# A change to a kernel

A Trainium2 kernel in raw Bass. Each change is traced through the code before it is run; then its result is given, and at the end why.

## The inputs

From the reference program:

~~~python
D_MODEL = 1024
BATCH = 1
SEQ = 512
DEPTH = 2
DEC_BATCH = 8
DEC_SEQ = 4
PAST_LEN = 4096
PAGE_SIZE = 128
N_MIXERS = 2
N_MLA_LAYERS = (DEPTH + 1) // 2
N_SWA_LAYERS = DEPTH // 2
RMS_EPS = 1e-6
ROPE_THETA = 10000.0
Q_BLOCK = 128
MLA_HEADS = 8
Q_LORA = 384
KV_LORA = 256
QK_NOPE = 128
QK_ROPE = 64
V_HEAD = 128
MLA_ROW = KV_LORA + QK_ROPE
MLA_SCALE = 1.0 / math.sqrt(QK_NOPE + QK_ROPE)
SWA_HEADS = 16
SWA_KV_HEADS = 4
SWA_GROUP = SWA_HEADS // SWA_KV_HEADS
SWA_HEAD_DIM = 64
WINDOW = 128
SWA_SCALE = 1.0 / math.sqrt(SWA_HEAD_DIM)
N_GROUPS = 4
EXPERTS_PER_GROUP = 8
N_EXPERTS = N_GROUPS * EXPERTS_PER_GROUP
TOP_K_IN_GROUP = 2
D_FF_EXPERT = 512
MOE_BLOCK = 128
kernel_name = 'hybrid_mla_swa_hmoe_step'
~~~

The reference program's inputs, by name, type and shape:

~~~text
x_prompt: float32 [1, 512, 1024]
x_sample: float32 [8, 4, 1024]
cache_mla: float32 [1, 320, 128, 320]
cache_swa_kv: float32 [1, 8, 128, 2, 4, 64]
page_table: int32 [8, 32]
norm_mix: float32 [2, 1024]
norm_ffn: float32 [2, 1024]
norm_final: float32 [1024]
mla_w_a: float32 [1, 1024, 704]
mla_q_norm: float32 [1, 384]
mla_wq_b: float32 [1, 384, 1536]
mla_kv_norm: float32 [1, 256]
mla_wkv_b: float32 [1, 256, 2048]
mla_wo: float32 [1, 1024, 1024]
swa_wqkv: float32 [1, 1024, 1536]
swa_bqkv: float32 [1, 1536]
swa_sinks: float32 [1, 16]
swa_wo: float32 [1, 1024, 1024]
swa_bo: float32 [1, 1024]
moe_w_group: float32 [2, 1024, 4]
moe_b_group: float32 [2, 4]
moe_w_expert: float32 [2, 1024, 32]
moe_b_expert: float32 [2, 32]
moe_w_gate: float32 [2, 32, 1024, 512]
moe_w_up: float32 [2, 32, 1024, 512]
moe_w_down: float32 [2, 32, 512, 1024]
~~~

## The kernel

This version passes the check below. Parts that the changes do not touch are left out, as marked.

~~~python
from contextlib import ExitStack
import concourse.bass as bass
from concourse import mybir
F32 = mybir.dt.float32
I32 = mybir.dt.int32
U32 = mybir.dt.uint32
ALU = mybir.AluOpType
ACT = mybir.ActivationFunctionType
X = mybir.AxisListType.X
XY = mybir.AxisListType.XY
P = 128
D = 1024
KD = D // P
SEQ, NB, NT = 512, 8, 4
NS = NB * NT
PT = SEQ // P
TILES = PT + 1
TOK = SEQ + NS
QL, CL, DR = 384, 256, 64
ROW = CL + DR
H, DN = 8, 128
PAIRS = H // 2
PAGES = 32
# ... lines 24 to 26 left out
MLA_SCALE = 1.0 / (DN + DR) ** 0.5
UNITS = H * PT
PIECES, BY_ACT, BY_DVE = 9, 4, 5
AT_STEP = ((0, 1), (2,), (3,), (4,), (5,), (6,), (7,), (8,))
SH, SKV, SD = 16, 4, 64
SG = SH // SKV
SUNITS = SH // 2
WIN = 128
SWA_SCALE = 1.0 / SD ** 0.5
# ... lines 36 to 52 left out
DMA = 16
# ... lines 54 to 60 left out
NORMED = (None, 0, None, TILES)
BACKS = (2, 2, 1)
# ... lines 63 to 69 stand in the diff
        list_ready lst_ready onehot_ready idx_ready hid_ready hidT_ready y1_ready y_added diag_ready
        keysT_ready qrep_dve y_ready zs_ready zp_ready zo_ready""",
    "scalar": """sumsq_ready root_ready hTa a_sq a_root cqT_ready q_act kv_act p_ready pT_m_ready oT_act
        wuk_act p_s_ready o_s_ready gexp_ready eexp_ready silu_ready y0_ready xeT_ready
        qrep_act pT_s_ready pTn_ready zpT_act""",
    "tensor": """hT_mm a_mm rowsT_mm q_mm swap_mm s_mm pT_mm o_mm oT_mm wuk_mm qlat_mm
        qk_mm new_mm pv_mm oc_mm oTs_mm wo_mm lg_mm rank_mm pre_mm
        listrow_mm idx_mm gu_mm ht_mm d_mm xt_mm
        qrep_mm pT_s_mm pTn_mm""",
# ... lines 79 to 131 left out
        self.mem, self.at, self.end = mem, start, end
    def take(self, *shape, dt=F32):
        n = 1
        for size in shape:
            n *= size
        v = self.mem[:, self.at:self.at + n]
        self.at += n
        assert self.at <= self.end, (self.at, self.end)
        if dt is not F32:
            v = v.bitcast(dt)
        if len(shape) == 2:
            v = v.rearrange("p (a b) -> p a b", a=shape[0])
        elif len(shape) == 3:
            v = v.rearrange("p (a b c) -> p a b c", a=shape[0], b=shape[1])
        elif len(shape) == 4:
            v = v.rearrange("p (a b c d) -> p a b c d", a=shape[0], b=shape[1], c=shape[2])
        return v
def build(nc, a, o):
    with ExitStack() as ctx:
        WORDS = 53120
        mem = ctx.enter_context(nc.sbuf_tensor("mem", [P, WORDS], F32))
        ps = ctx.enter_context(nc.psum_tensor("ps", [P, 8, 512], F32))
        sig = {}
# ... lines 155 to 162 left out
        def happened(name, k):
            return k + AHEAD + (LATER[name][1] if name in LATER else 0)
        def landed(name, k):
            base, before = LATER.get(name, (name, 0))
            return (k + before if base in POOLS else k + before + AHEAD) * DMA
# ... lines 168 to 181 left out
        before = keep.take(P)
# ... lines 183 to 214 left out
        over = Arena(mem, rest, rest + PAGES * ROW)
# ... lines 216 to 218 left out
        over = Arena(mem, rest, rest + PAGES * ROW)
        wo_m = over.take(KD, D)
        cqT = m.take(3, TOK)
        cT = m.take(2, TOK)
        krT = [m.take(TOK) for _ in range(2)]
        m.at = max(m.at, work)
# ... lines 225 to 234 left out
        qnS = m.take(H, NS)
        qrS = m.take(PAIRS, NS)
# ... lines 237 to 245 left out
        wqp = m.take(3, 2 * (DN + DR))
        wkp = m.take(2, 4 * DN)
        qraw = m.take(TOK)
        units_from = m.at
        p_m = [m.take(SEQ) for _ in range(2)]
        pT_m = [m.take(PT, P) for _ in range(2)]
        soft = [m.take(4) for _ in range(2)]
        odd_pair = pair_buffers()
        qr, qn, kn, v_m = zip(even_pair, odd_pair)
# ... lines 255 to 269 stand in the diff
        p_s = gain
        s = Arena(mem, rest + 2 * PAGES * ROW + 3 * TOK, work)
        o_s[0] = s.take(NB, CL)
# ... lines 273 to 278 stand in the diff
        dg = s.take(4, PARTS)
        over = Arena(mem, cq_at, cq_at + 2 * QL + CL + 2 * DR + QL)
# ... lines 281 to 287 stand in the diff
        rankm = r.take(TILES, FETCHES)
        code = r.take(2, TILES, FETCHES)
# ... lines 290 to 304 left out
        r.at = moe_end - 96 - P
# ... lines 306 to 318 left out
        for at in te_from:
# ... lines 320 to 359 left out
        over = Arena(mem, w.at - 2 * NB - 1 - (P + NB * NS) - 2 * NB * NS - 24 - KD * NS - 2 * D, moe_end)
        kbuf = over.take(NB, SKV * SD)
# ... lines 362 to 367 left out
            return x[0:n, cols(T * D + c0, c1 - c0)]
        def page_numbers(engine, b, j):
# ... lines 370 to 383 stand in the diff
        def _(sp):
            start_counts(sp, "sync")
# ... lines 386 to 396 left out
            wkv = a["mla_wkv_b"][0].rearrange("(k p) n -> p k n", p=P)
# ... lines 398 to 413 left out
            def load_pair(j):
                sp.wait_ge(sig["q_mm"], happened("q_mm", PIECES * j - 2))
                for hh in range(2):
                    head = (2 * j + hh) * (DN + DR)
                    sp.dma_start(wqp[:, :, hh * DN:(hh + 1) * DN], wq[:, :, head:head + DN]).then_inc(sig["wqp_in"], DMA)
                    sp.dma_start(wqp[:, :, 2 * DN + hh * DR:2 * DN + (hh + 1) * DR], wq[:, :, head + DN:head + DN + DR]
                                 ).then_inc(sig["wqp_in"], DMA)
                sp.wait_ge(sig["q_mm"], happened("q_mm", PIECES * j))
                sp.dma_start(wkp, wkv[:, :, j * 4 * DN:(j + 1) * 4 * DN]).then_inc(sig["wkp_in"], DMA)
# ... lines 423 to 427 left out
                sp.dma_start(rw[L][:, :, NG:], a["moe_w_expert"][L].rearrange("(p k) n -> p k n", k=KD)
                             ).then_inc(sig["rw_in"], DMA)
# ... lines 430 to 442 stand in the diff
            sp.wait_ge(sig["pv_mm"], happened("pv_mm", PARTS - 2))
            sp.dma_start(wo_m, a["mla_wo"][0].rearrange("(k p) n -> p k n", p=P)).then_inc(sig["wo_in"], DMA)
# ... lines 445 to 447 left out
            for k in range(2):
                sp.dma_start(wuv[:, k], wkv_heads[:, k, :, 1, :]).then_inc(sig["wkvb_in"], DMA)
            def experts(L):
# ... lines 451 to 507 left out
                sp.wait_ge(sig["moe_done"], happened("moe_done", L + 1))
# ... lines 509 to 523 left out
            sp.dma_start(out_s[:, 0:P - NT, :], cache[:, NT:P, :]).then_inc(sig["windows_out"], DMA)
# ... lines 525 to 530 left out
            for b in range(NB):
                for part, src in ((0, qkr[:, SH * SD:]), (1, vb[:, PT, :])):
                    sp.dma_start(out_s[b, P - NT:P, part * SKV * SD:(part + 1) * SKV * SD],
                                 src[b * NT:(b + 1) * NT, :]).then_inc(sig["windows_out"], DMA)
# ... lines 535 to 546 left out
        def _(g):
# ... lines 548 to 554 left out
            for dst, src in ((qgain, row(a["mla_q_norm"][0])), (kvgain, row(a["mla_kv_norm"][0])),
                             (cos_tok, a["c_cos_tok"]), (sin_tok, a["c_sin_tok"]), (causal[:, SEQ - P:], a["c_causal"]), (swap, a["c_swap"]), (cosT, a["c_cosT"]), (sinT, a["c_sinT"])):
                g.dma_start(dst, src).then_inc(sig["mlaconst_in"], DMA)
            def load_pages(b, par, first):
                with g.Fori(first, PAGES) as j:
                    page = g.value_load(ptab[0:1, bass.ds(b * PAGES + j, 1)], min_val=0, max_val=PHYS - 1)
                    g.dma_start(pages_flat[par][:, bass.ds(j * ROW, ROW)],
                                a["cache_mla"][0][bass.ds(page, 1)].rearrange("a p c -> p (a c)")
# ... lines 563 to 581 stand in the diff
                for n, j in enumerate(mine):
                    if n % 8 == 0:
# ... lines 584 to 588 left out
            def experts(L):
# ... lines 590 to 662 left out
                g.sem_inc(sig["moe_done"], 1)
# ... lines 664 to 669 left out
            g.drain().then_inc(sig["z_clear"], 1)
            g.wait_ge(sig["swaconst_in"], landed("swaconst_in", 6))
            g.dma_start(mask_z, a["c_mask_z"]).then_inc(sig["swaconst_in"], DMA)
            g.wait_ge(sig["z_clear"], happened("z_clear", 1))
# ... lines 674 to 681 left out
                g.tensor_tensor(xt(T, n), xt(T, n), bo[0:n, :], ALU.add).then_inc(sig["bo_added"], 1)
            experts(1)
        @block.scalar
        def _(act):
            start_counts(act, "scalar")
            def copy(out, in_):
                return act.activation(out, in_, ACT.Copy)
# ... lines 689 to 716 left out
            def late_half(T):
                n = rows_of(T)
                act.wait_ge(sig["a_mm"], happened("a_mm", T - 1))
                act.wait_ge(sig["hT_mm"], happened("hT_mm", T + 1))
                for k in range(KD // 2, KD):
                    last = act.activation(hT_m[T % 2][:, k, 0:n], ps[:, 1, (k - 4) * P:(k - 4) * P + n], ACT.Copy,
                                          scale=gainT_m[:, k:k + 1])
                last.then_inc(sig["hTa"], 1)
            def squares(T):
                act.wait_ge(sig["x_in"] if T else sig["x_first_in"], landed("x_in", 2) if T else landed("x_first_in", 1))
                act.activation(v_m[0].rearrange("p t n -> p (t n)"), xt(T), ACT.Square, accum_out=sumsq[:, T:T + 1])
                act.drain().then_inc(sig["sumsq_ready"], 1)
            def latent(T):
                n = rows_of(T)
                A = 2 + 4 * (T % 2)
                act.wait_ge(sig["a_mm"], happened("a_mm", T + 1))
# ... lines 733 to 761 left out
            def piece(j, n):
                if n not in (0, 3, 5, 7):
                    return
                act.wait_ge(sig["q_mm"], happened("q_mm", PIECES * j + n + 1))
                if n == 0:
                    act.wait_ge(sig["qr_ready"], happened("qr_ready", j))
                    copy(qraw[:, 0:SEQ], ps[:, 6, :]).then_inc(sig["q_act"], 1)
                if n == 3:
                    copy(kn[j % 2][0], ps[:, 7, :]).then_inc(sig["q_act"], 1)
                if n == 5:
                    copy(qn[j % 2][0], ps[:, 7, :]).then_inc(sig["q_act"], 1)
                if n == 7:
                    copy(v_m[j % 2][:, 0:2, :], ps[:, 7, :].rearrange("p (t n) -> p t n", t=2)).then_inc(sig["q_act"], 1)
            def exponentials(u):
                nk = (u % PT + 1) * P
                act.wait_ge(sig["nm_ready"], happened("nm_ready", u + 1))
                act.activation(p_m[u % 2][:, 0:nk], p_m[u % 2][:, 0:nk], ACT.Exp, bias=soft[u % 2][:, 0:1],
                               scale=-1.0, accum_out=soft[u % 2][:, 2:3])
                act.drain().then_inc(sig["p_ready"], 1)
            def weights_T_m(u):
                qi = u % PT
                act.wait_ge(sig["pT_mm"], happened("pT_mm", u + 1))
                act.wait_ge(sig["o_mm"], happened("o_mm", u - 1))
                copy(pT_m[u % 2][:, 0:qi + 1, :], ps[:, 2 + u % 2, 0:(qi + 1) * P].rearrange("p (t n) -> p t n", t=qi + 1)
                     ).then_inc(sig["pT_m_ready"], 1)
# ... lines 787 to 792 stand in the diff
            for u in range(UNITS):
                j, q = divmod(u, 2 * PT)
                if u + 1 < UNITS:
                    exponentials(u + 1)
# ... lines 797 to 820 stand in the diff
                if u % 2:
                    act.activation(pn[0:NS, b, :], sn[0:NS, b, :], ACT.Exp, bias=nm_s[0:NS, u:u + 1],
                                   scale=MLA_SCALE, accum_out=ln_s[0:NS, b:b + 1])
                act.wait_ge(sig["pT_s_mm"], happened("pT_s_mm", u))
                for r, total in ((0, l_s), (1, l2_s)):
                    act.activation(p_s.rearrange("p (n r y k) -> p r n y k", n=8, r=2, y=2)[:, r],
                                   ps[:, 2 * (u % 2) + r, 0:2 * P].rearrange("p (n k) -> p n k", n=8
                                                                             ).unsqueeze(2).broadcast_to([P, 8, 2, NS]), ACT.Exp,
                                   bias=nm_s[:, u:u + 1], scale=MLA_SCALE, accum_out=total[:, u:u + 1])
                act.drain().then_inc(sig["p_s_ready"], 1)
            def weights_T(u):
                act.wait_ge(sig["pv_mm"], happened("pv_mm", max(u - 1, 0)))
                act.wait_ge(sig["pT_s_mm"], happened("pT_s_mm", u + 1))
                for i in range(4):
                    rows = slice(32 * i, 32 * (i + 1))
# ... lines 836 to 838 left out
                if u % 2:
                    act.wait_ge(sig["pTn_mm"], happened("pTn_mm", u // 2 + 1))
                    copy(pTn[0:NS, :], ps[0:NS, 6, 0:NS]).then_inc(sig["pTn_ready"], 1)
            def values(u):
                act.wait_ge(sig["pv_mm"], happened("pv_mm", u + 1))
                copy(o_s[u % 2][:, u // 2, :], ps[:, 7, 0:CL]).then_inc(sig["o_s_ready"], 1)
# ... lines 845 to 854 left out
            def experts(L):
# ... lines 856 to 875 left out
                def rows_T(q, b):
                    act.wait_ge(sig["xt_mm"], happened("xt_mm", NE * L + q + 1))
                    copy(xeT[b], ps[:, 5, :].rearrange("p (k t) -> p k t", k=KD)).then_inc(sig["xeT_ready"], 1)
                act.wait_ge(sig["first_mm"], happened("first_mm", MADE * L + 1))
                copy(sg[0:BLK, :], ps[0:BLK, 5, :]).then_inc(sig["first_act"], 1)
# ... lines 881 to 884 left out
                def rows_back_0(e, i, b):
                    act.wait_ge(sig["d_mm"], happened("d_mm", NE * L + e + 1))
                    act.wait_ge(sig[f"scattered{b}"], landed(f"scattered{b}", STORES * L + i + 1))
                    copy(ye[b][0:BLK, 0:FF], ps[0:BLK, 2 + b, :]).then_inc(sig["y0_ready"], 1)
                def made(k):
                    act.wait_ge(sig["first_mm"], happened("first_mm", MADE * L + k + 1))
                    copy(xe[0][0:BLK, 0:FF], ps[0:BLK, 7, :]).then_inc(sig["first_act"], 1)
# ... lines 892 to 933 left out
            def window(q):
                T, n = q // SUNITS, P if q < SUNITS else 2 * P
                act.wait_ge(sig["wscore_ev"], happened("wscore_ev", q + 1))
                for c in range(2):
                    act.activation(sw[q % 2][:, c, 0:n], sw[q % 2][:, c, 0:n], ACT.Exp, bias=mw[q % 2][:, c:c + 1],
                                   scale=-1.0, accum_out=mw[q % 2][:, 4 + c:5 + c])
# ... lines 940 to 1019 left out
        def _(v):
# ... lines 1021 to 1042 left out
            def latent(T):
# ... lines 1044 to 1046 left out
                v.wait_ge(sig["sumsq_ready"], happened("sumsq_ready", T + 1))
# ... lines 1048 to 1077 left out
            def latent_T(T):
# ... lines 1079 to 1083 left out
                v.drain().then_inc(sig["cT_ready"], 1)
# ... lines 1085 to 1087 left out
            v.wait_ge(sig["mlaconst_in"], landed("mlaconst_in", 8))
# ... lines 1089 to 1097 left out
            def piece(j, n):
                if n not in (1, 2, 4, 6, 8):
                    return
                v.wait_ge(sig["q_mm"], happened("q_mm", PIECES * j + n + 1))
                if n == 1:
                    v.tensor_copy(qnS[:, 2 * j:2 * j + 2, :], ps[:, 7, 0:2 * NS].rearrange("p (h t) -> p h t", h=2))
                    v.tensor_copy(qraw[:, SEQ:], ps[:, 7, 2 * NS:3 * NS])
                    v.drain().then_inc(sig["kv_dve"], 1)
                if n == 2:
                    v.tensor_tensor(qsw[:, 0:SEQ], ps[:, 6, :], sinT[:, 0:SEQ], ALU.mult)
                    v.tensor_tensor(qsw[:, SEQ:], ps[:, 7, P:P + NS], sinT[:, SEQ:], ALU.mult)
                    v.drain().then_inc(sig["kv_dve"], 1)
# ... lines 1110 to 1113 left out
                    v.drain().then_inc(sig["qr_ready"], 1)
                if n == 4:
                    v.tensor_copy(kn[j % 2][1], ps[:, 6, :]).then_inc(sig["kv_dve"], 1)
                if n == 6:
                    v.tensor_copy(qn[j % 2][1], ps[:, 6, :]).then_inc(sig["kv_dve"], 1)
                if n == 8:
                    v.tensor_copy(v_m[j % 2][:, 2:4, :], ps[:, 6, :].rearrange("p (t n) -> p t n", t=2)).then_inc(sig["kv_dve"], 1)
            def largest_m(u):
# ... lines 1122 to 1124 left out
                v.tensor_tensor_reduce(out=p_m[u % 2][:, 0:nk], in0=ps[:, u % 2, 0:nk], in1=causal[:, SEQ - nk:],
                                       scale=-MLA_SCALE, scalar=3e38, op0=ALU.add, op1=ALU.min, accum_out=soft[u % 2][:, 0:1])
                v.drain().then_inc(sig["nm_ready"], 1)
            def weights_m(u):
                nk = (u % PT + 1) * P
                v.wait_ge(sig["p_ready"], happened("p_ready", u + 1))
                v.reciprocal(soft[u % 2][:, 3:4], soft[u % 2][:, 2:3])
# ... lines 1132 to 1137 stand in the diff
            weights_m(0)
            for u in range(UNITS):
                j, q = divmod(u, 2 * PT)
                if u + 1 < UNITS:
                    largest_m(u + 1)
                    weights_m(u + 1)
# ... lines 1144 to 1150 stand in the diff
                    v.drain()
            def keys_T(u, g):
# ... lines 1153 to 1160 left out
                v.transpose(keysT[u % 2][:, g * QUARTER * ROW:(g + 1) * QUARTER * ROW],
                            pages_flat[b % 2][:, n * QUARTER * ROW:(n + 1) * QUARTER * ROW]).then_inc(sig["keysT_ready"], 1)
            def largest(u):
# ... lines 1164 to 1170 left out
                if u % 2:
                    v.tensor_tensor(other_s[:, at], other_s[:, at], mn[:, b:b + 1], ALU.max)
                    v.drain()
                v.tensor_scalar(nm_s[:, at], other_s[:, at], m_s[:, at], -MLA_SCALE, ALU.max, ALU.mult
                                ).then_inc(sig["nms_ready"], 1)
            v.memset(mn, NEG)
# ... lines 1177 to 1213 stand in the diff
            v.drain()
            v.tensor_tensor(m_s, m_s, other_s, ALU.max)
# ... lines 1216 to 1252 left out
            v.drain().then_inc(sig["qlat_ready"], 1)
# ... lines 1254 to 1588 left out
            def scores(q):
                u, n = q % SUNITS, P if q < SUNITS else 2 * P
                v.wait_ge(sig["wscore_mm"], happened("wscore_mm", q + 1))
                v.wait_ge(sig["wpT_mm"], happened("wpT_mm", q - 1))
                for c in range(2):
                    v.tensor_tensor_reduce(out=sw[q % 2][:, c, 0:n], in0=ps[:, c, 0:n], in1=mask[:, 2 * P - n:],
                                           scale=-SWA_SCALE, scalar=negs[:, 2 * u + c:2 * u + c + 1],
                                           op0=ALU.add, op1=ALU.min, accum_out=mw[q % 2][:, c:c + 1])
                v.drain()
                v.tensor_tensor(mw[q % 2][:, 6:8], sinks[:, 2 * u:2 * u + 2], mw[q % 2][:, 0:2], ALU.add)
                v.drain().then_inc(sig["wscore_ev"], 1)
# ... lines 1600 to 1801 left out
        def _(pe):
            start_counts(pe, "tensor")
            def mm(out, lhsT, rhs, start, stop):
                return pe.matmul(out, lhsT, rhs, start=start, stop=stop)
            def flip(out, in_):
                n, at = in_.shape[0], in_.start_partition()
                return pe.transpose(out, in_, ident[at:at + n, at:at + n])
# ... lines 1809 to 1817 left out
            def latent(T):
# ... lines 1819 to 1833 left out
                last.then_inc(sig["a_mm"], 1)
            def latent_T(T):
# ... lines 1836 to 1838 left out
                pe.wait_ge(sig["cT_ready"], happened("cT_ready", T))
# ... lines 1840 to 1843 left out
                flip(ps[0:DR, 5, CL:CL + n], rowbuf[0:n, CL:ROW]).then_inc(sig["rowsT_mm"], 1)
# ... lines 1845 to 1854 left out
            pe.wait_ge(sig["cT_ready"], happened("cT_ready", TILES))
            pe.wait_ge(sig["mlaconst_in"], landed("mlaconst_in", 8))
            def piece(j, n):
                bank, par = 6 + n % 2, j % 2
                if n == 0:
                    pe.wait_ge(sig["wqp_in"], landed("wqp_in", 4 * (j + 1)))
                    pe.wait_ge(sig["kv_dve"], happened("kv_dve", BY_DVE * j))
                    for k in range(3):
                        last = mm(ps[:, 6, :], wqp[:, k, 2 * DN:3 * DN], cqT[:, k, 0:SEQ], k == 0, k == 2)
                if n == 1:
                    pe.wait_ge(sig["q_act"], happened("q_act", BY_ACT * j))
# ... lines 1866 to 1869 left out
                if n == 2:
                    pe.wait_ge(sig["q_act"], happened("q_act", BY_ACT * j + 1))
                    pe.wait_ge(sig["kv_dve"], happened("kv_dve", BY_DVE * j + 1))
                    mm(ps[:, 6, :], swap, qraw[:, 0:SEQ], True, True)
                    last = mm(ps[:, 7, P:P + NS], swap, qraw[:, SEQ:], True, True)
                if n in (3, 4):
                    pe.wait_ge(sig["wkp_in"], landed("wkp_in", j + 1))
                    pe.wait_ge(sig["kv_dve"], happened("kv_dve", BY_DVE * j + 2))
                    for k in range(2):
                        last = mm(ps[:, 10 - n, :], wkp[:, k, 2 * (n - 3) * DN:(2 * (n - 3) + 1) * DN], cT[:, k, 0:SEQ], k == 0, k == 1)
                if n in (5, 6):
                    if n == 5:
                        pe.wait_ge(sig["q_act"], happened("q_act", BY_ACT * j + 2))
                    else:
                        pe.wait_ge(sig["kv_dve"], happened("kv_dve", BY_DVE * j + 3))
                    for k in range(3):
                        last = mm(ps[:, 12 - n, :], wqp[:, k, (n - 5) * DN:(n - 4) * DN], cqT[:, k, 0:SEQ], k == 0, k == 2)
                if n in (7, 8):
                    if n == 7:
                        pe.wait_ge(sig["q_act"], happened("q_act", BY_ACT * j + 3))
                    else:
                        pe.wait_ge(sig["kv_dve"], happened("kv_dve", BY_DVE * j + 4))
# ... lines 1892 to 1897 left out
                last.then_inc(sig["q_mm"], 1)
            def scores_m(u):
                j, hh, qi = u // (2 * PT), u // PT % 2, u % PT
                nk = (qi + 1) * P
                if u % (2 * PT) == 0:
                    pe.wait_ge(sig["q_act"], happened("q_act", BY_ACT * j + 3))
                    pe.wait_ge(sig["kv_dve"], happened("kv_dve", BY_DVE * j + 4))
                    pe.wait_ge(sig["qr_ready"], happened("qr_ready", j + 1))
                pe.wait_ge(sig["nm_ready"], happened("nm_ready", u - 1))
                mm(ps[:, u % 2, 0:nk], qn[j % 2][hh][:, qi * P:nk], kn[j % 2][hh][:, 0:nk], True, False)
                mm(ps[:, u % 2, 0:nk], qr[j % 2][:, qi * P:nk], krT[hh][:, 0:nk], False, True).then_inc(sig["s_mm"], 1)
            def weights_T_m(u):
                pe.wait_ge(sig["o_m_ready"], happened("o_m_ready", u + 1))
                pe.wait_ge(sig["pT_m_ready"], happened("pT_m_ready", u - 1))
                for t in range(u % PT + 1):
                    last = flip(ps[:, 2 + u % 2, t * P:(t + 1) * P], p_m[u % 2][:, t * P:(t + 1) * P])
                last.then_inc(sig["pT_mm"], 1)
            def values_m(u):
                j, hh, qi = u // (2 * PT), u // PT % 2, u % PT
                if u % (2 * PT) == 0:
                    pe.wait_ge(sig["q_act"], happened("q_act", BY_ACT * (j + 1)))
                    pe.wait_ge(sig["kv_dve"], happened("kv_dve", BY_DVE * (j + 1)))
                if qi == 0:
                    pe.wait_ge(sig["oT_act"], happened("oT_act", u // PT - 1))
                pe.wait_ge(sig["pT_m_ready"], happened("pT_m_ready", u + 1))
                for t in range(qi + 1):
# ... lines 1924 to 1929 stand in the diff
            for u in range(UNITS):
                j, q = divmod(u, 2 * PT)
                if u + 1 < UNITS:
                    scores_m(u + 1)
# ... lines 1934 to 1963 stand in the diff
                    pe.wait_ge(sig["p_s_ready"], happened("p_s_ready", max(u - 1, 0)))
                    pe.wait_ge(sig["keysT_ready"], happened("keysT_ready", 2 * u + 2))
                for j in range(j0, j1):
                    for r in range(2):
                        rows = slice(64 * r, 64 * (r + 1))
                        for g in range(2):
                            block_ = keysT[u % 2][rows, g * QUARTER * ROW:(g + 1) * QUARTER * ROW].rearrange("p (n c) -> p n c", n=8)
                            last = mm(ps[64 * g:64 * (g + 1), 2 * (u % 2) + r, 0:2 * P].rearrange("p (n k) -> p n k", n=8),
                                      qpairs[j][rows, b, :], block_[:, :, 32 * j:32 * (j + 1)], j == 0, j == ROW // 32 - 1)
# ... lines 1973 to 1978 stand in the diff
                    last = flip(ps[:, 4 + n // 4, n % 4 * P:(n % 4 + 1) * P], p_s[:, n * P:(n + 1) * P])
                last.then_inc(sig["pT_s_mm"], 1)
                if u % 2:
                    pe.wait_ge(sig["pTn_ready"], happened("pTn_ready", u // 2))
                    flip(ps[0:NS, 6, 0:NS], pn[0:NS, u // 2, :]).then_inc(sig["pTn_mm"], 1)
            def values(u):
# ... lines 1985 to 1987 left out
                for i in range(4):
                    for G in range(4):
                        g, n = G // 2, 2 * i + G % 2
                        last = mm(ps[G * NS:(G + 1) * NS, 7, 0:CL], pT_s[u % 2][:, n, g, :],
                                  page[:, 8 * g + n, 0:CL], i == 0, i == 3 and (G > 0 or u % 2 == 0))
                    if i == 1:
                        last.then_inc(sig["page_mm"], 1)
                if u % 2:
# ... lines 1996 to 2011 stand in the diff
                weights_T(u)
                if u + 1 < PARTS:
                    scores(u + 1, ROW // 64, ROW // 32)
                values(u)
            def project_out(n_, c0=0, c1=2, k0=0, k1=H):
# ... lines 2017 to 2019 left out
                for c, k in ([(c, k) for k in range(H) for c in range(2)] if n == NS else
# ... lines 2021 to 2046 left out
            pe.wait_ge(sig["qlat_ready"], happened("qlat_ready", 2))
# ... lines 2048 to 2053 left out
            pe.wait_ge(sig["wkvb_in"], landed("wkvb_in", 4))
# ... lines 2055 to 2078 left out
            def experts(L):
# ... lines 2080 to 2127 left out
                for T in range(TILES):
                    for c in range(2):
                        rows = xt(T).rearrange("p (f k) -> p f k", k=KD)[:, :, 4 * c:4 * c + 4]
# ... lines 2131 to 2301 left out
            def scores(q):
                T, u = divmod(q, SUNITS)
                lo = max(T - 1, 0) * P
                if u == 0:
                    pe.wait_ge(sig["wk_ev"], happened("wk_ev", T + 1))
                if u % 4 == 0:
                    pe.wait_ge(sig["wq_ev"], happened("wq_ev", 2 * T + u // 4 + 1))
                pe.wait_ge(sig["wscore_ev"], happened("wscore_ev", q))
                for c in range(2):
                    last = mm(ps[:, c, 0:(T + 1) * P - lo], qT_w[T % 2][c * SD:(c + 1) * SD, u, :],
                              kT_w[c * SD:(c + 1) * SD, u // 2, lo:(T + 1) * P], True, True)
                last.then_inc(sig["wscore_mm"], 1)
# ... lines 2314 to 2360 left out
            for q in range(PT * SUNITS):
# ... lines 2362 to 2374 left out
                if T == 2:
# ... lines 2376 to 2385 left out
                    if u == 7:
# ... lines 2387 to 2389 left out
                        for b in range(NB):
                            for g in range(SKV):
                                at, rows = slice(g * NS, (g + 1) * NS), slice(g % 2 * SD, (g % 2 + 1) * SD)
# ... lines 2393 to 2396 left out
                if T == 3:
# ... lines 2398 to 2414 left out
                    if u == 7:
                        pe.wait_ge(sig["zpT_act"], happened("zpT_act", 2))
                        pe.wait_ge(sig["zpT_dve"], happened("zpT_dve", 2))
                        for g in range(SKV):
                            to, at = slice(g % 2 * SD, (g % 2 + 1) * SD), g // 2 * NB * SG * NT
                            mm(ps[to, 4, at:at + NB * SG * NT].rearrange("p (b r) -> p b r", b=NB), vb[0:NS, PT, g * SD:(g + 1) * SD],
                               pTn_z[0:NS, :, g * NS:g * NS + SG * NT], g < 2, False)
                        for b in range(NB):
                            for g in range(SKV):
                                to = slice(g % 2 * SD, (g % 2 + 1) * SD)
# ... lines 2425 to 2479 left out
        np.eye(P, dtype=f), (r[:, None] < r[None, :]).astype(f), np.ones((P, P), f), col(np.arange(BLK)),
        col(np.arange(NE)), col(np.arange(NE) - 1024), col(BLK * np.arange(1, MORE + 1)), r[:, None].astype(f),
        (tok - FAR).astype(f), (2 * tok - FAR).astype(f), (tok < TOK).astype(f)], axis=1)
    at = np.arange(TOK)
# ... lines 2484 to 2518 left out
~~~

## The check

Each version is built for the chip and then run in the instruction-level simulator with its race detector on. The run must end, and the outputs must be finite and agree with the reference within bounds. A version can fail by a data race, a semaphore race, a deadlock, NaN or inf, wrong values, a read of memory that it has not written, or a refusal by the build. The simulator fills memory that was never written with NaN and refuses most reads of bytes that still belong to an earlier tile. The race detector takes semaphore waits and drains, with what follows from them, as order. Queue order serves between TensorE's matmuls and transposes, except in the row-tile case below; on another engine it does not order a compute instruction's write after an earlier compute instruction's read, whatever the distance. It also counts as data races, when nothing orders them, two engines on one PSUM bank and 32-partition quadrant, reads included; two matmuls from different row tiles of one tiling mode into one bank and quadrant; and two Pool instructions in which different Q7 cores both read or both write the same 16 partitions, the cores being counted from each operand's start partition. A wait on an engine's compute instruction covers its earlier compute instructions. Most reads of SBUF or PSUM bytes last written under another tensor's name are refused, padding included.

## Change 1, to the kernel above

~~~diff
--- before.py
+++ after.py
@@ -63,7 +63,7 @@
 OUT_MM = (("wo_mm", TILES + 1), ("wlong_mm", 23))
 LAST_FIRST = (0, 1, 2, PT, PT - 1)
 EVENTS = {
-    "pool": "moe_done z_clear bo_added q_clear",
+    "pool": "moe_done z_clear bo_added",
     "vector": """x_pad meansq h_ready hTb a_ms rows_ready cT_ready kv_dve qr_ready
         nm_ready o_m_ready wuk_dve qlat_ready nms_ready
         olat_ready oTs_ready wo_added lg_ready gsub_ready esub_ready sel_ready nb_ready
@@ -255,15 +255,14 @@
         cqjunk = p_m[0][:, 0:QL]
         s = Arena(mem, samples_from, units_from)
         keysT = [s.take(HALF * ROW)]
-        wuk = mem[:, s.at:s.at + 2 * H * DN].rearrange("p (k h n) -> p k h n", k=2, h=H)
+        wuk = x[:, 0:2 * H * DN].rearrange("p (k h n) -> p k h n", k=2, h=H)
+        wukT = x[:, 2 * H * DN:4 * H * DN].rearrange("p (h k c) -> p h k c", h=H, k=2)
         o_s = [None, s.take(NB, CL)]
         qpairs = [x[:, j * NB * 2 * NS:(j + 1) * NB * 2 * NS].rearrange("p (b q) -> p b q", b=NB) for j in range(8)]
         qpairs.append(s.take(NB, 2 * NS))
-        qmix = s.take(NB, NS)
         s = Arena(mem, units_from, WORDS)
         keysT.append(s.take(HALF * ROW))
         qpairs.append(s.take(NB, 2 * NS))
-        wukT = keysT[1][:, 0:H * 2 * P].rearrange("p (h k c) -> p h k c", h=H, k=2)
         wuv = keysT[1][:, 0:2 * H * DN].rearrange("p (k h n) -> p k h n", k=2, h=H)
         pT_s = [cqT.rearrange("p k t -> p (k t)")[:, n * 4 * P:(n + 1) * 4 * P].rearrange("p (n g h) -> p n g h", n=8, g=2) for n in range(2)]
         qlat = cqT.rearrange("p k t -> p (k t)")[:, 8 * P:8 * P + 2 * NB * NS].rearrange("p (k b q) -> p k b q", k=2, b=NB)
@@ -273,6 +272,7 @@
         mg, lg_s = (s.take(4, PARTS) for _ in range(2))
         s.at = rest + 2 * PAGES * ROW + 7 * TOK
         sel32 = s.take(NS)
+        of_side = s.take(2)
         pTn = s.take(NS)
         mn, ln_s, mt, lt_s = (s.take(NB) for _ in range(4))
         m_s, other_s, nm_s, l_s, l2_s, w_s = (s.take(PARTS) for _ in range(6))
@@ -281,7 +281,7 @@
         olatT = over.take(2, H, NS)
         pick = olatT.rearrange("p k h t -> p (k h t)").rearrange("p (j r) -> p j r", j=4)
         smask = over.take(NB, NS)
-        over.at += NB * NS
+        qmix = over.take(NB, NS)
         sn = over.take(NB, NS)
         pn = over.take(NB, NS)
         r = Arena(mem, work, moe_end)
@@ -370,14 +370,9 @@
             return nc.values_load_multi_w_load_instructions(
                 ptab[0:1, b * PAGES + j:b * PAGES + j + 8], (engine,), min_val=0, max_val=PHYS - 1,
                 skip_runtime_bounds_check_because="the table holds numbers of pages of the cache, and a transfer checks its own bounds")[1]
-        def query_pairs(copy, n, i):
-            rows, q = slice(32 * i, 32 * (i + 1)), slice(i % 2 * NS, (i % 2 + 1) * NS)
-            if n < 4:
-                return copy(x[rows, 2 * n * NB * 2 * NS:2 * (n + 1) * NB * 2 * NS].rearrange("p (j b q) -> p j b q", j=2, b=NB)[:, :, :, q],
-                            ps[rows, n, :].rearrange("p (j b q) -> p j b q", j=2, b=NB))
-            for j in range(2):
-                last = copy(qpairs[8 + j][rows, :, q], ps[rows, n, j * NB * NS:(j + 1) * NB * NS].rearrange("p (b q) -> p b q", b=NB))
-            return last
+        def query_pairs(n, y):
+            to = x[:, 4 * n * NB * NS:4 * (n + 1) * NB * NS].rearrange("p (c q) -> p c q", q=2 * NS)
+            return to[:, :, y * NS:(y + 1) * NS], ps[:, 6 + n % 2, :].rearrange("p (c q) -> p c q", q=NS), of_side[:, y:y + 1]
         def unit(q):
             return divmod(q, PT)
         @block.sync
@@ -430,13 +425,14 @@
             with sp.Fori(0, PT) as T:
                 rows_out(T)
             rows_out(PT)
+            wkv_heads = wkv.rearrange("p k (h c n) -> p k h c n", h=H, c=2)
             for j in range(1, PAIRS):
+                if j == PAIRS - 1:
+                    sp.wait_ge(sig["a_mm"], happened("a_mm", TILES))
+                    sp.wait_ge(sig["sumsq_ready"], happened("sumsq_ready", TILES))
+                    for k in range(2):
+                        sp.dma_start(wuk[:, k], wkv_heads[:, k, :, 0, :]).then_inc(sig["wkvb_in"], DMA)
                 load_pair(j)
-            wkv_heads = wkv.rearrange("p k (h c n) -> p k h c n", h=H, c=2)
-            sp.wait_ge(sig["qr_ready"], happened("qr_ready", PAIRS))
-            sp.wait_ge(sig["q_mm"], happened("q_mm", PIECES * PAIRS))
-            for k in range(2):
-                sp.dma_start(wuk[:, k], wkv_heads[:, k, :, 0, :]).then_inc(sig["wkvb_in"], DMA)
             sp.wait_ge(sig["ptab_in"], landed("ptab_in", 1))
             for b in range(2, NB):
                 load_pages(b)
@@ -563,19 +559,12 @@
                                 ).then_inc(sig[f"late_pages{par}"], DMA)
             g.wait_ge(sig["a_mm"], happened("a_mm", TILES))
             g.wait_ge(sig["sumsq_ready"], happened("sumsq_ready", TILES))
-            g.memset(x[:, 0:8 * NB * 2 * NS], 0.0)
-            g.drain().then_inc(sig["q_clear"], 1)
             g.wait_ge(sig["ptab_in"], landed("ptab_in", 1))
             load_pages(0, 0, 0)
             load_pages(1, 1, 0)
-            g.wait_ge(sig["oT_act"], happened("oT_act", H))
+            g.wait_ge(sig["cT_ready"], happened("cT_ready", TILES))
             g.dma_start(smask, a["c_smask"]).then_inc(sig["mlaconst_in"], DMA)
             g.dma_start(sel32, a["c_sel32"]).then_inc(sig["mlaconst_in"], DMA)
-            g.wait_ge(sig["o_mm"], happened("o_mm", UNITS))
-            g.memset(qpairs[9], 0.0)
-            g.wait_ge(sig["wuk_mm"], happened("wuk_mm", 4))
-            g.memset(qpairs[8], 0.0)
-            g.drain().then_inc(sig["q_clear"], 1)
             for b in range(2, NB):
                 mine = [16 * i + 8 + j for i in range(2) for j in range(8)]
                 at = [page for i in range(2) for page in page_numbers(mybir.EngineType.Pool, b, mine[8 * i])]
@@ -787,6 +776,23 @@
             def head_out(hh):
                 act.wait_ge(sig["o_mm"], happened("o_mm", PT * (hh + 1)))
                 copy(oT[:, hh, 0:SEQ], ps[:, 4 + hh % 2, :]).then_inc(sig["oT_act"], 1)
+            def sample_queries(q):
+                if q < 2:
+                    act.wait_ge(sig["wuk_mm"], happened("wuk_mm", 2 * q + 1))
+                    copy(wukT[:, 4 * q:4 * q + 2], ps[:, 6, :].rearrange("p (h k c) -> p h k c", h=2, k=2)
+                         ).then_inc(sig["wuk_act"], 1)
+                if q == 2:
+                    act.wait_ge(sig["qlat_mm"], happened("qlat_mm", 1))
+                    copy(qlat[:, 1].rearrange("p b (h t) -> p b h t", h=H),
+                         ps[:, 6, H * NS:2 * H * NS].rearrange("p (h b t) -> p b h t", h=H, b=NB))
+                    act.drain().then_inc(sig["wuk_act"], 1)
+                if q in (3, 4):
+                    n = 2 * (q - 3)
+                    act.wait_ge(sig["qrep_mm"], happened("qrep_mm", n + 1))
+                    for y in range(2):
+                        to, from_, side = query_pairs(n, y)
+                        last = act.activation(to, from_, ACT.Copy, scale=side)
+                    last.then_inc(sig["qrep_act"], 1)
             for n in range(PIECES):
                 piece(0, n)
             exponentials(0)
@@ -797,24 +803,19 @@
                 if j + 1 < PAIRS:
                     for n in AT_STEP[q]:
                         piece(j + 1, n)
+                else:
+                    sample_queries(q)
                 if u and u % PT == 0:
                     head_out(u // PT - 1)
                 weights_T_m(u)
             head_out(H - 1)
-            for n in range(0, 4, 2):
-                act.wait_ge(sig["wuk_mm"], happened("wuk_mm", n + 1))
-                copy(wukT[:, 2 * n:2 * n + 2], ps[:, n, :].rearrange("p (h k c) -> p h k c", h=2, k=2)
-                     ).then_inc(sig["wuk_act"], 1)
-            act.wait_ge(sig["qlat_mm"], happened("qlat_mm", 1))
-            copy(qlat[:, 1].rearrange("p b (h t) -> p b h t", h=H),
-                 ps[:, 5, 0:H * NS].rearrange("p (h b t) -> p b h t", h=H, b=NB))
-            act.drain().then_inc(sig["wuk_act"], 1)
-            act.wait_ge(sig["q_clear"], happened("q_clear", 2))
-            for n in range(0, 5, 2):
-                act.wait_ge(sig["qrep_mm"], happened("qrep_mm", n + 1))
-                for i in range(4):
-                    last = query_pairs(copy, n, i)
-                last.then_inc(sig["qrep_act"], 1)
+            act.wait_ge(sig["qrep_mm"], happened("qrep_mm", 5))
+            for j in range(2):
+                for y in range(2):
+                    last = act.activation(qpairs[8 + j][:, :, y * NS:(y + 1) * NS],
+                                          ps[:, 6, j * NB * NS:(j + 1) * NB * NS].rearrange("p (b q) -> p b q", b=NB),
+                                          ACT.Copy, scale=of_side[:, y:y + 1])
+            last.then_inc(sig["qrep_act"], 1)
             def weigh(u):
                 act.wait_ge(sig["nms_ready"], happened("nms_ready", u + 1))
                 b = u // 2
@@ -1132,6 +1133,30 @@
                 v.drain()
                 v.tensor_scalar(p_m[u % 2][:, 0:nk], p_m[u % 2][:, 0:nk], soft[u % 2][:, 3:4], None, ALU.mult
                                 ).then_inc(sig["o_m_ready"], 1)
+            def sample_queries(q):
+                if q == 0:
+                    for c in range(2):
+                        v.tensor_copy(qmix[0:DR].rearrange("p b (j c t) -> p c j b t", c=2, t=NT)[:, c],
+                                      qrS[c * DR:(c + 1) * DR].rearrange("p j (b t) -> p j b t", b=NB))
+                    for i in range(4):
+                        for y in range(2):
+                            v.memset(of_side[32 * i:32 * (i + 1), y:y + 1], float(i % 2 == y))
+                if q < 2:
+                    v.wait_ge(sig["wuk_mm"], happened("wuk_mm", 2 * q + 2))
+                    v.tensor_copy(wukT[:, 4 * q + 2:4 * q + 4], ps[:, 7, :].rearrange("p (h k c) -> p h k c", h=2, k=2)
+                                  ).then_inc(sig["wuk_dve"], 1)
+                if q == 2:
+                    v.wait_ge(sig["qlat_mm"], happened("qlat_mm", 1))
+                    v.tensor_copy(qlat[:, 0].rearrange("p b (h t) -> p b h t", h=H),
+                                  ps[:, 6, 0:H * NS].rearrange("p (h b t) -> p b h t", h=H, b=NB))
+                    v.drain().then_inc(sig["qlat_ready"], 1)
+                if q in (3, 4):
+                    n = 2 * (q - 3) + 1
+                    v.wait_ge(sig["qrep_mm"], happened("qrep_mm", n + 1))
+                    for y in range(2):
+                        to, from_, side = query_pairs(n, y)
+                        last = v.tensor_scalar(to, from_, side, None, ALU.mult)
+                    last.then_inc(sig["qrep_dve"], 1)
             for n in range(PIECES):
                 piece(0, n)
             largest_m(0)
@@ -1144,7 +1169,9 @@
                 if j + 1 < PAIRS:
                     for n in AT_STEP[q]:
                         piece(j + 1, n)
-                if u == UNITS - 8:
+                else:
+                    sample_queries(q)
+                if u == UNITS - 12:
                     v.wait_ge(sig["rw_in"], landed("rw_in", 6))
                     for L in range(2):
                         v.tensor_tensor(rw[L], rw[L], gainT_ffn[:, L].unsqueeze(2).broadcast_to([P, KD, NG + NE]), ALU.mult)
@@ -1177,37 +1204,24 @@
             v.wait_ge(sig["o_mm"], happened("o_mm", UNITS - 2 * PT))
             keys_T(0, 0)
             keys_T(0, 1)
-            for n in range(1, 4, 2):
-                v.wait_ge(sig["wuk_mm"], happened("wuk_mm", n + 1))
-                v.tensor_copy(wukT[:, 2 * n:2 * n + 2], ps[:, n, :].rearrange("p (h k c) -> p h k c", h=2, k=2)
-                              ).then_inc(sig["wuk_dve"], 1)
-            for c in range(2):
-                v.tensor_copy(qmix[0:DR].rearrange("p b (j c t) -> p c j b t", c=2, t=NT)[:, c],
-                              qrS[c * DR:(c + 1) * DR].rearrange("p j (b t) -> p j b t", b=NB))
-            v.wait_ge(sig["qlat_mm"], happened("qlat_mm", 1))
-            v.tensor_copy(qlat[:, 0].rearrange("p b (h t) -> p b h t", h=H),
-                          ps[:, 4, 0:H * NS].rearrange("p (h b t) -> p b h t", h=H, b=NB))
-            v.drain().then_inc(sig["qlat_ready"], 1)
+            v.wait_ge(sig["o_mm"], happened("o_mm", UNITS))
             keys_T(1, 0)
-            v.wait_ge(sig["q_clear"], happened("q_clear", 1))
-            for n in range(1, 5, 2):
-                v.wait_ge(sig["qrep_mm"], happened("qrep_mm", n + 1))
-                for i in range(4):
-                    last = query_pairs(v.tensor_copy, n, i)
-                last.then_inc(sig["qrep_dve"], 1)
             keys_T(1, 1)
-            v.wait_ge(sig["new_mm"], happened("new_mm", 1))
-            v.wait_ge(sig["mlaconst_in"], landed("mlaconst_in", 10))
-            for b in range(NB):
-                at, g = slice(b % 4 * NS, (b % 4 + 1) * NS), b // 4
-                v.tensor_tensor(sn[0:NS, b, :], ps[at, 7, CL + g * NS:CL + (g + 1) * NS], smask[at, b, :], ALU.add)
-            v.drain()
-            v.tensor_reduce(mn[0:NS], sn[0:NS], X, ALU.max)
-            v.drain()
-            v.tensor_copy(mn[NS:2 * NS], mn[0:NS])
-            v.drain()
+            def new_scores():
+                v.wait_ge(sig["new_mm"], happened("new_mm", 1))
+                v.wait_ge(sig["mlaconst_in"], landed("mlaconst_in", 10))
+                for b in range(NB):
+                    at, g = slice(b % 4 * NS, (b % 4 + 1) * NS), b // 4
+                    v.tensor_tensor(sn[0:NS, b, :], ps[at, 7, CL + g * NS:CL + (g + 1) * NS], smask[at, b, :], ALU.add)
+                v.drain()
+                v.tensor_reduce(mn[0:NS], sn[0:NS], X, ALU.max)
+                v.drain()
+                v.tensor_copy(mn[NS:2 * NS], mn[0:NS])
+                v.drain()
             for u in range(PARTS):
                 largest(u)
+                if u == 0:
+                    new_scores()
                 if u + 2 < PARTS:
                     keys_T(u + 2, 0)
                     keys_T(u + 2, 1)
@@ -1924,6 +1938,51 @@
                     last = mm(ps[:, 4 + hh, qi * P:(qi + 1) * P], v_m[j % 2][:, t, hh * DN:(hh + 1) * DN], pT_m[u % 2][:, t, :],
                               t == 0, t == qi)
                 last.then_inc(sig["o_mm"], 1)
+            def sample_queries(q):
+                if q < 2:
+                    if q == 0:
+                        pe.wait_ge(sig["wkvb_in"], landed("wkvb_in", 2))
+                        pe.wait_ge(sig["q_act"], happened("q_act", BY_ACT * PAIRS))
+                        pe.wait_ge(sig["kv_dve"], happened("kv_dve", BY_DVE * PAIRS))
+                    for n in range(2):
+                        if q and n == 0:
+                            pe.wait_ge(sig["wuk_act"], happened("wuk_act", 1))
+                        elif q:
+                            pe.wait_ge(sig["wuk_dve"], happened("wuk_dve", 1))
+                        for i in range(4):
+                            hh, k = 4 * q + 2 * n + i // 2, i % 2
+                            last = flip(ps[:, 6 + n, i * P:(i + 1) * P], wuk[:, k, hh, :])
+                        last.then_inc(sig["wuk_mm"], 1)
+                if q == 2:
+                    pe.wait_ge(sig["wuk_act"], happened("wuk_act", 2))
+                    pe.wait_ge(sig["wuk_dve"], happened("wuk_dve", 2))
+                    for k in range(2):
+                        for hh in range(H):
+                            last = mm(ps[:, 6, (k * H + hh) * NS:(k * H + hh + 1) * NS], wukT[:, hh, k, :], qnS[:, hh, :], True, True)
+                    last.then_inc(sig["qlat_mm"], 1)
+                if 3 <= q < 6:
+                    if q == 3:
+                        pe.wait_ge(sig["qlat_ready"], happened("qlat_ready", 1))
+                        pe.wait_ge(sig["wuk_act"], happened("wuk_act", 3))
+                    for n in range(2 * (q - 3), min(2 * (q - 2), 5)):
+                        if n % 2:
+                            pe.wait_ge(sig["qrep_dve"], happened("qrep_dve", n // 2))
+                        else:
+                            pe.wait_ge(sig["qrep_act"], happened("qrep_act", n // 2))
+                        for j in range(2 * n, 2 * n + 2):
+                            rows, from_ = (slice(0, P), qlat[:, j // 4]) if j < 8 else (slice(0, DR), qmix[0:DR])
+                            last = mm(ps[:, 6 + n % 2, j % 2 * NB * NS:(j % 2 + 1) * NB * NS], pick[rows, j % 4, :],
+                                      from_.rearrange("p b q -> p (b q)"), True, True)
+                        last.then_inc(sig["qrep_mm"], 1)
+                if q == 6:
+                    pe.wait_ge(sig["qrep_dve"], happened("qrep_dve", 2))
+                    for g in range(2):
+                        for k in range(2):
+                            mm(ps[:, 7, CL + g * NS:CL + (g + 1) * NS], qlat[:, k, 4 * g:4 * g + 4, :].rearrange("p b q -> p (b q)"),
+                               cT[:, k, SEQ:], k == 0, False)
+                        last = mm(ps[:, 7, CL + g * NS:CL + (g + 1) * NS], qmix[0:DR, 4 * g:4 * g + 4, :].rearrange("p b q -> p (b q)"),
+                                  krT[0][0:DR, SEQ:], False, True)
+                    last.then_inc(sig["new_mm"], 1)
             for n in range(PIECES):
                 piece(0, n)
             scores_m(0)
@@ -1934,30 +1993,12 @@
                 if j + 1 < PAIRS:
                     for n in AT_STEP[q]:
                         piece(j + 1, n)
+                else:
+                    sample_queries(q)
                 if u:
                     values_m(u - 1)
                 weights_T_m(u)
             values_m(UNITS - 1)
-            pe.wait_ge(sig["oT_act"], happened("oT_act", H))
-            pe.wait_ge(sig["wkvb_in"], landed("wkvb_in", 2))
-            for n in range(4):
-                for i in range(4):
-                    hh, k = 2 * n + i // 2, i % 2
-                    last = flip(ps[:, n, i * P:(i + 1) * P], wuk[:, k, hh, :])
-                last.then_inc(sig["wuk_mm"], 1)
-            pe.wait_ge(sig["wuk_act"], happened("wuk_act", 2))
-            pe.wait_ge(sig["wuk_dve"], happened("wuk_dve", 2))
-            for k in range(2):
-                for hh in range(H):
-                    last = mm(ps[:, 4 + k, hh * NS:(hh + 1) * NS], wukT[:, hh, k, :], qnS[:, hh, :], True, True)
-            last.then_inc(sig["qlat_mm"], 1)
-            pe.wait_ge(sig["qlat_ready"], happened("qlat_ready", 1))
-            pe.wait_ge(sig["wuk_act"], happened("wuk_act", 3))
-            for j in range(ROW // 32):
-                rows, q = (slice(0, P), qlat[:, j // 4]) if j < 8 else (slice(0, DR), qmix[0:DR])
-                last = mm(ps[:, j // 2, j % 2 * NB * NS:(j % 2 + 1) * NB * NS], pick[rows, j % 4, :], q.rearrange("p b q -> p (b q)"), True, True)
-                if j % 2:
-                    last.then_inc(sig["qrep_mm"], 1)
             def scores(u, j0, j1):
                 b = u // 2
                 if j0 == 0:
@@ -1973,6 +2014,8 @@
                 if j1 == ROW // 32:
                     last.then_inc(sig["qk_mm"], 1)
             def weights_T(u):
+                if u == 0:
+                    pe.wait_ge(sig["oT_act"], happened("oT_act", H))
                 pe.wait_ge(sig["p_s_ready"], happened("p_s_ready", u + 1))
                 pe.wait_ge(sig["pT_s_ready"], happened("pT_s_ready", u))
                 for n in range(8):
@@ -1996,16 +2039,9 @@
                     pe.wait_ge(sig["pTn_ready"], happened("pTn_ready", u // 2 + 1))
                     last = mm(ps[0:NS, 7, 0:CL], pTn[0:NS, :], rowbuf[0:NS, 0:CL], False, True)
                 last.then_inc(sig["pv_mm"], 1)
-            for g in range(2):
-                for k in range(2):
-                    mm(ps[:, 7, CL + g * NS:CL + (g + 1) * NS], qlat[:, k, 4 * g:4 * g + 4, :].rearrange("p b q -> p (b q)"),
-                       cT[:, k, SEQ:], k == 0, False)
-                last = mm(ps[:, 7, CL + g * NS:CL + (g + 1) * NS], qmix[0:DR, 4 * g:4 * g + 4, :].rearrange("p b q -> p (b q)"),
-                          krT[0][0:DR, SEQ:], False, True)
-            last.then_inc(sig["new_mm"], 1)
+            scores(0, 0, 8)
             pe.wait_ge(sig["qrep_act"], happened("qrep_act", 3))
-            pe.wait_ge(sig["qrep_dve"], happened("qrep_dve", 2))
-            scores(0, 0, ROW // 32)
+            scores(0, 8, ROW // 32)
             for u in range(PARTS):
                 if u + 1 < PARTS:
                     scores(u + 1, 0, ROW // 64)
~~~

### Trace

1. The hunks, in order.
- EVENTS: `q_clear` leaves the pool list.
- Layout: `wuk` becomes x words 0 to 2048 and `wukT` x words 2048 to 4096. `qmix` leaves the samples arena for the `over` gap of NB*NS = 256 words. `of_side` (2 words) is added after `sel32`.
- `query_pairs`: now returns views of x, of bank 6 + n % 2 and of an `of_side` column.
- sync: `wuk` loads move ahead of `load_pair(3)`, with waits on `a_mm` and `sumsq_ready`.
- Pool: three memsets and two `q_clear` increments go; `smask`/`sel32` wait on `cT_ready`.
- ScalarE: `sample_queries(q)` added for units 24 to 31; the old tail is replaced by the n = 4 copies.
- VectorE: the same kind of function; `rw` scaling moves to `UNITS - 12`; an `o_mm` wait is added; `new_scores()` runs after `largest(0)`.
- TensorE: `sample_queries(q)` takes over the transposes, qlat, qrep and new-score matmuls on banks 6 and 7; the old tail goes; `scores(0)` is split; an `oT_act` wait is added.

2. `over` space: the arena is 2*384 + 256 + 128 + 384 = 1536 words. `olatT` 512, `smask` 256, `qmix` 256, `sn` 256 and `pn` 256 make 1536. It fits with the gap filled. For `s`, growth is 2 words; `work` is defined in a line left out, so the total cannot be formed.

3. Is `q_clear` still waited on? The printed uses on Pool, ScalarE and VectorE are all removed. The zeros they made are replaced by multiplying by `of_side`, whose columns are 1.0 on partition blocks where `i % 2 == y` and 0.0 elsewhere. Each n writes both halves y = 0 and y = 1, so every word of `qpairs` is written. VectorE writes `of_side` at q == 0 and later drains before `qlat_ready`. TensorE waits on that before `qrep_mm`, which ScalarE awaits before its first read of `of_side`. Closed.

4. Does the `wuk` DMA overwrite live x? It waits `happened("a_mm", TILES)` and the same for `sumsq_ready`, the pair that guarded the old Pool memset of x. TensorE's hT transposes precede its `a_mm` matmuls. TensorE reads `wuk` after `landed("wkvb_in", 2)`; the two `wuv` loads come behind the printed `pv_mm` wait and cannot supply that count early. No fault appears in the printed lines.

5. Transposes, u = 24, q = 0. TensorE waits `q_act` 16 and `kv_dve` 20, so all nine pieces of pair 3 are out of banks 6 and 7. It flips heads 0 and 1 to bank 6 (`wuk_mm` 1), then heads 2 and 3 to bank 7 (`wuk_mm` 2). ScalarE waits 1 and reads bank 6; VectorE waits 2 and reads bank 7. At q = 1 TensorE waits `wuk_act` 1 for bank 6 and `wuk_dve` 1 for bank 7, and reaches counts 3 and 4; the readers wait 3 and 4. Each bank has one reader. Closed.

6. qlat, u = 26, q = 2. TensorE waits `wuk_act` 2 and `wuk_dve` 2, then writes `ps[:, 6, (k * H + hh) * NS:...]`. For k = 0 that is columns 0 to 256, for k = 1 columns 256 to 512: one bank, all 128 partitions. `qlat_mm` becomes 1. ScalarE waits for it and runs `copy(qlat[:, 1]..., ps[:, 6, H * NS:2 * H * NS]...)`. VectorE waits for the same count and runs `v.tensor_copy(qlat[:, 0]..., ps[:, 6, 0:H * NS]...)`. Formerly the halves were `ps[:, 4 + k, ...]`, banks 4 and 5.
Question: does anything order these two reads? The Trainium skill's PSUM page says ScalarE and VectorE touching one bank and quadrant at once collide, even with reads on both sides and disjoint columns.

7. Orders around the pair at u = 26.
- ScalarE: `exponentials(27)` increments `p_ready`, then `sample_queries(2)`, then `weights_T_m(26)`.
- VectorE: `largest_m(27)`, `weights_m(27)` waiting for that `p_ready`, then `sample_queries(2)`.
The `p_ready` increment comes before ScalarE's copy, so VectorE's wait does not cover the copy. ScalarE's earlier wait on `nm_ready` is met before VectorE's copy. ScalarE's copy is followed by `wuk_act` 3, and only TensorE waits on that, at q == 3. VectorE's copy is followed by `qlat_ready`, awaited by TensorE. Neither engine waits on the other between the shared `qlat_mm` wait and its read. The two are unordered on every schedule. This is a data race by the bank rule.

8. Do the qrep matmuls hold? n = 0..4 alternates banks 6 and 7. n = 0 follows `qlat_ready` 1 and `wuk_act` 3, so both readers of bank 6 are done. n = 2 waits `qrep_act` 1, n = 3 waits `qrep_dve` 1, n = 4 waits `qrep_act` 2. ScalarE reads even n and VectorE odd n. Writes to x words 0 to 4096 follow the flips that read `wuk` and the matmuls that read `wukT`, by `qrep_mm` after them on TensorE. Closed.

9. Can the interleaving deadlock? TensorE at u = 25 needs `wuk_act` 1, which ScalarE gives at u = 24 after `exponentials(25)`; that depends on `scores_m(25)`, issued at TensorE's step 24. At u = 27 it needs `qlat_ready` from VectorE's step 26, whose waits rest on `scores_m(27)`, issued at step 26 ahead of the qlat matmuls. No cycle appears.

10. New scores on bank 7: TensorE waits `qrep_dve` 2 before writing columns 256 to 320. VectorE now reads them after `largest(0)` has raised `nms_ready` 1. ScalarE's `weigh(0)` can then lead to `weights_T(0)` and `values(0)`, which writes bank 7 columns 0 to 256. The wait `keysT_ready` 4 precedes `new_scores()` and does not cover its reads. The first waits of `values` are left out, so this second suspicion stays open.

11. Ranking. The two copies of qlat out of bank 6 at unit 26 are certain on every schedule and come before the possible bank 7 conflict. The forecast is a data race reported on PSUM bank 6 between the ScalarE and VectorE reads. The remaining uncertainty is in left-out lines about space.

Verdict before the run: it fails with a data race (chance of passing: 4 in 100).

### Result

The version failed with a data race.

~~~text
PsumBankConflict: PSUM bank conflict (core 0): Activation READ(ps) and the earlier DVE READ(ps) both use PSUM bank 6, partitions 0-31, and nothing orders them: the earlier instruction is DVE instruction #260 and engine Activation is only synchronized with DVE instructions through #257.
Prior Instruction I-4105 : DVE TensorCopy wait:S[qlat_mm]>=3 out=[dt.float32@mem_set+29300:[[53120, 128], [1, 256]]] in=[dt.float32@ps_set+3072:[[4096, 128], [4, 8], [32, 8], [1, 4]]] 
[cut]
~~~

## Trying a fix

Steps 6 and 7 found this: both reads follow `qlat_mm`, unordered in bank 6, as the message reports. A repair must separate them; free bank 7 takes ScalarE's half. Step 10's reads in `new_scores()` likely race with `values(0)` on bank 7, so TensorE waits for them too.

~~~diff
--- before.py
+++ after.py
@@ -785,5 +785,5 @@
                     act.wait_ge(sig["qlat_mm"], happened("qlat_mm", 1))
                     copy(qlat[:, 1].rearrange("p b (h t) -> p b h t", h=H),
-                         ps[:, 6, H * NS:2 * H * NS].rearrange("p (h b t) -> p b h t", h=H, b=NB))
+                         ps[:, 7, 0:H * NS].rearrange("p (h b t) -> p b h t", h=H, b=NB))
                     act.drain().then_inc(sig["wuk_act"], 1)
                 if q in (3, 4):
@@ -1959,5 +1959,5 @@
                     for k in range(2):
                         for hh in range(H):
-                            last = mm(ps[:, 6, (k * H + hh) * NS:(k * H + hh + 1) * NS], wukT[:, hh, k, :], qnS[:, hh, :], True, True)
+                            last = mm(ps[:, 6 + k, hh * NS:(hh + 1) * NS], wukT[:, hh, k, :], qnS[:, hh, :], True, True)
                     last.then_inc(sig["qlat_mm"], 1)
                 if 3 <= q < 6:
@@ -2049,4 +2049,6 @@
                 if u + 1 < PARTS:
                     scores(u + 1, ROW // 64, ROW // 32)
+                if u == 0:
+                    pe.wait_ge(sig["keysT_ready"], happened("keysT_ready", 5))
                 values(u)
             def project_out(n_, c0=0, c1=2, k0=0, k1=H):
~~~

`wuk_act` 2 and `wuk_dve` 2 free both banks before the qlat matmuls; `qlat_ready` 1 and `wuk_act` 3 guard their reuse. `keysT_ready` 5 comes from `keys_T(2, 0)`, issued after `new_scores()`, so it covers the bank 7 reads. That call has left-out waits; they likely need only `scores(0)` and pages already loaded, so a deadlock is unlikely. Space and lifetimes of `qmix` and `of_side` rest on left-out lines and remain the larger risk. Chance of passing: 72 in 100.

The patched version passed the check.

The run bears out the bank split as a cure of the reported conflict; the patched version was not run on a chip. It does not show that the `keysT_ready` 5 wait was needed: no run tested that hunk alone, and both the race it meets and its freedom from deadlock were guesses at left-out lines. The wait holds `values(0)` until `keys_T(2, 0)` has finished, which is more than the reads in `new_scores()` ask for. The unit-24-to-31 interleaving stays.

## Why change 1 failed

The rule is in the check's text and on the skill's PSUM page: two engines on one bank and 32-partition quadrant conflict when nothing orders them, reads included, and by the page even where the columns are disjoint. Before the change `ps[:, 4 + k, ...]` gave each reader its own bank, so the shared `qlat_mm` count needed no order between them. On a chip (not run) overlapping reads raise `PSUM_COLLISION` and mostly return wrong data, by the same page.

The trace in hindsight. Steps 6 and 7 decided it: one `qlat_mm` count, two engines, one bank, no wait between them. The result settles the read-read question of step 6. It does not settle the bank 7 doubt of step 10, which rests on the left-out first waits of `values`. The patched version orders that place by its own wait, so its pass does not tell whether those left-out waits would have sufficed. Steps 2 and 4 could not see the arena bound and any other users of x, which lie in left-out lines.

To carry over. When matmul results that two engines drain are moved from separate PSUM banks into one bank and 32-partition quadrant, look for an order between the two readers, direct or through a third engine; disjoint columns and a shared producer semaphore do not order them.
